# A change to a kernel

A Trainium2 kernel in Tile for eight cores. Each change is traced through the code before it is run; then its result is given, and at the end why.

## The inputs

From the reference program:

~~~python
D_MODEL = 1024
BATCH = 1
SEQ = 1024
DEPTH = 1
HEAD_DIM = 64
D_MIX = 2 * D_MODEL
A_HEADS = D_MIX // 4 // HEAD_DIM
A_WIDTH = A_HEADS * HEAD_DIM
A_PATTERNS = ((128, 1), (512, 4), (2048, 16))
B_WIDTH = D_MIX // 2
B_HEADS = B_WIDTH // HEAD_DIM
B_GROUPS = 2
B_STATE = 128
B_CONV = 4
B_CHUNK = 128
C_HEADS = D_MIX // 4 // HEAD_DIM
C_KV_HEADS = 2
C_REP = C_HEADS // C_KV_HEADS
C_WIDTH = C_HEADS * HEAD_DIM
C_KV_WIDTH = C_KV_HEADS * HEAD_DIM
C_WINDOW = 128
BAND_BLOCK = 128
NORM_EPS = 1e-6
A_COLS = 4 * A_WIDTH
B_CONV_CH = B_WIDTH + 2 * B_GROUPS * B_STATE
B_COLS = B_WIDTH + B_CONV_CH + B_HEADS
C_COLS = 2 * C_WIDTH + 2 * C_KV_WIDTH
IN_COLS = A_COLS + B_COLS + C_COLS
kernel_name = "hymba_dilated_ssd_sinkswa_trunk"
_drawn_inputs = setup_float32
def setup_float32(seed: int = 0) -> dict:
    key = jax.random.key(0)
    ks = jax.random.split(key, 16)
    f32 = jnp.float32
    x = jax.random.normal(ks[0], (BATCH, SEQ, D_MODEL), f32)
    c = jax.random.normal(ks[1], (BATCH, D_MODEL), f32)
    ada_w = jax.random.normal(ks[2], (DEPTH, D_MODEL, 3 * D_MODEL), f32) * (0.5 * D_MODEL ** -0.5)
    ada_b = jax.random.normal(ks[3], (DEPTH, 3 * D_MODEL), f32) * 0.02
    pre_norm_w = 1.0 + 0.02 * jax.random.normal(ks[4], (DEPTH, D_MODEL), f32)
    post_norm_w = 1.0 + 0.02 * jax.random.normal(ks[5], (DEPTH, D_MODEL), f32)
    w_in = jax.random.normal(ks[6], (DEPTH, D_MODEL, IN_COLS), f32) * D_MODEL ** -0.5
    conv_w = jax.random.normal(ks[7], (DEPTH, B_CONV, B_CONV_CH), f32) * B_CONV ** -0.5
    conv_b = 0.02 * jax.random.normal(ks[8], (DEPTH, B_CONV_CH), f32)
    dt0 = jnp.exp(jax.random.uniform(ks[9], (DEPTH, B_HEADS), f32,
                                     math.log(1e-3), math.log(1e-1)))
    dt_bias = dt0 + jnp.log(-jnp.expm1(-dt0))
    a_log = jnp.log(jax.random.uniform(ks[10], (DEPTH, B_HEADS), f32, 1.0, 16.0))
    d_skip = 1.0 + 0.02 * jax.random.normal(ks[11], (DEPTH, B_HEADS), f32)
    ssm_norm_w = 1.0 + 0.02 * jax.random.normal(ks[12], (DEPTH, B_WIDTH), f32)
    sinks = 0.5 * jax.random.normal(ks[13], (DEPTH, C_HEADS), f32)
    w_out = jax.random.normal(ks[14], (DEPTH, D_MIX, D_MODEL), f32) * D_MIX ** -0.5
    return {"x": x, "c": c, "ada_w": ada_w, "ada_b": ada_b, "pre_norm_w": pre_norm_w,
            "post_norm_w": post_norm_w, "w_in": w_in, "conv_w": conv_w, "conv_b": conv_b,
            "dt_bias": dt_bias, "a_log": a_log, "d_skip": d_skip, "ssm_norm_w": ssm_norm_w,
            "sinks": sinks, "w_out": w_out}
def setup_float32(seed=0):
    import zlib
    import numpy as np
    out = dict(_drawn_inputs(seed))
    spreads = {}
    factors = {'pre_norm_w': 6.903,
     'post_norm_w': 22.452,
     'conv_b': 64.0,
     'd_skip': 200.0,
     'ssm_norm_w': 200.0,
     'sinks': 200.0}
    for name, (base, spread) in spreads.items():
        noise = np.random.default_rng([zlib.crc32(name.encode()), seed]).standard_normal(out[name].shape)
        drawn = base * np.exp(spread * noise) if base else spread * noise
        out[name] = __import__('jax').numpy.asarray(drawn.astype(out[name].dtype))
    for name, factor in factors.items():
        out[name] = (out[name] * factor).astype(out[name].dtype)
    return out
def setup_inputs():
    return {k: jnp.asarray(v).astype(jnp.bfloat16) for k, v in setup_float32(0).items()}
~~~

## The kernel

This version passes the check below. Parts that the changes do not touch are left out, as marked.

~~~python
import math
import ml_dtypes
import numpy as np
# ... lines 4 to 9 stand in the diff
BF = mybir.dt.bfloat16
F32 = mybir.dt.float32
ET = mybir.EngineType
AXES = ("core_a", "core_b", "hbm")
GROUPS = [list(range(8))]
LN2 = math.log(2.0)
NEG = -1e30
EPS = 1e-6
CA, CZB, CX, CDT, CQ = 0, 2048, 3072, 4608, 4624
def input_shard_spec():
    return {"ada_w": (None, None, AXES), "ada_b": (None, AXES)}
def _consts():
    p = np.arange(128)[:, None]
    f = np.arange(128)[None, :]
    ident = (p == f).astype(np.float32)
# ... lines 25 to 38 left out
    main = np.concatenate([ident, u, v, cbm, e0, ones], 1)
# ... lines 40 to 50 left out
def kernel(tc, ins, outs):
    nc = tc.nc
    x, c, w_in, w_out = ins["x"], ins["c"], ins["w_in"], ins["w_out"]
    out = outs[0]
    te, ve, sc, gp, sy = nc.tensor, nc.vector, nc.scalar, nc.gpsimd, nc.sync
    main_np, mask_np, cm_np, rm_np = _consts()
    d_main = nc.inline_tensor(main_np, name="k_main")
    d_mask = nc.inline_tensor(mask_np, name="k_mask")
    d_cm = nc.inline_tensor(cm_np, name="k_cm")
    d_rm = nc.inline_tensor(rm_np, name="k_rm")
    W = w_in[0]
    with (
        tc.sbuf_pool(name="sb", bufs=1) as sb,
        tc.sbuf_pool(name="wk", bufs=2) as wk,
        tc.psum_pool(name="ps", bufs=2) as ps,
        tc.manual_schedule(engines={ET.PE, ET.SP}),
    ):
        def psS(dt=F32):
            return ps.tile([128, 1024 if dt == F32 else 2048], dt, name="psS", tag="S")
        def psT():
            return ps.tile([128, 1024], BF, name="psT", tag="T")
        def psM():
            return ps.tile([128, 512], F32, name="psM", tag="M")
# ... lines 74 to 86 stand in the diff
        sc.dma_start(xh[:], x[0].rearrange("(b p) n -> b p n", p=128)[bass.ds((pa + 7) % 8, 1), 125:128, :].rearrange("b p n -> (b p) n"))
        kmain = sb.tile([128, 768], BF, name="kmain")
        sy.dma_start(kmain[:], d_main[:, :])
        ident, U, V = kmain[:, 0:128], kmain[:, 128:256], kmain[:, 256:384]
        CBM, E0, ONES = kmain[:, 384:512], kmain[:, 512:640], kmain[:, 640:768]
        adab = sb.tile([1, 384], BF, name="adab")
        sy.dma_start(adab[:], ins["ada_b"][:, :])
# ... lines 94 to 117 stand in the diff
        cth = sb.tile([128, 8], F32, name="cth")
        sc.activation(cth[:], cps[:, 0:8], ACT.Tanh, scale=0.5)
        cact = sb.tile([128, 8], BF, name="cact")
        ve.scalar_tensor_tensor(cact[:], cth[:], 1.0, cps[:, 0:8], ALU.add, ALU.mult)
# ... lines 122 to 134 stand in the diff
        ve.tensor_tensor_reduce(junk2[0:3, :], xh[:], xh[:], 1.0, 0.0, ALU.mult, ALU.add, ssq[0:3, 1:2])
        ms = sb.tile([128, 2], F32, name="ms")
# ... lines 137 to 153 stand in the diff
        mc = psM()
        for k in range(16):
            te.matmul(mc[:, k : k + 1], aflat[:, 128 * k : 128 * k + 128], oneb[:, 0:1], start=True, stop=True)
        modc = sb.tile([128, 16], F32, name="modc")
# ... lines 158 to 200 stand in the diff
        sy.dma_start(pwb[:], ins["post_norm_w"][0].partition_broadcast(128))
        sink = sb.tile([128, 8], BF, name="sink")
        sy.dma_start(sink[:], ins["sinks"][0].partition_broadcast(128))
# ... lines 204 to 209 stand in the diff
        gp.memset(KT[64:128, :], 0.0)
        VA = sb.tile([128, 8, 65], BF, name="VA")
        gp.memset(VA[:, :, 64:65], 2.0)
        szA = sb.tile([128, 8, 64], BF, name="szA")
        yA = sb.tile([128, 8, 64], BF, name="yA")
        def A_qk(hf):
            t = psM()
            for k in range(8):
                te.matmul(t[:], wqk[:, k, :], hv[:, 4 * hf : 4 * hf + 4, k, :], start=k == 0, stop=k == 7)
            s = slice(512 * hf, 512 * hf + 512)
            sc.activation(QT[0:64, s], t[0:64, :], ACT.Copy, scale=0.125 / LN2)
            ve.tensor_copy(KT[0:64, s], t[64:128, :])
        def A_vz(hf):
            t = psM()
            for b in range(4):
                for k in range(8):
                    te.matmul(t[:, 128 * b : 128 * b + 128], hv[:, 4 * hf + b, k, :], wvz[:, k, :], start=k == 0, stop=k == 7)
            tv = t[:].rearrange("p (b n) -> p b n", b=4)
            ve.tensor_copy(VA[:, 4 * hf : 4 * hf + 4, 0:64], tv[:, :, 0:64])
            th = wk.tile([128, 4, 64], F32, name="thA")
            sc.activation(th[:], tv[:, :, 64:128], ACT.Tanh, scale=0.5)
            ve.scalar_tensor_tensor(szA[:, 4 * hf : 4 * hf + 4, :], th[:], 1.0, tv[:, :, 64:128], ALU.add, ALU.mult)
        pv = ve.partition_id()
        hP = sb.tile([128, 8, 128], BF, name="hP")
        def C_prev():
# ... lines 235 to 242 stand in the diff
        ve.scalar_tensor_tensor(dn[:], du[:], -1.0, du[:], ALU.mult, ALU.max)
        de = sb.tile([128, 16], F32, name="de")
        sc.activation(de[:], dn[:], ACT.Exp, scale=-1.0)
        dl = sb.tile([128, 16], F32, name="dl")
        sc.activation(dl[:], de[:], ACT.Ln, bias=1.0)
        dt = sb.tile([128, 16], F32, name="dt")
        ve.scalar_tensor_tensor(dt[:], du[:], 0.0, dl[:], ALU.max, ALU.add)
        av = sb.tile([128, 16], F32, name="av")
        sc.activation(av[:], bc16[:, 1, :], ACT.Exp)
        dta = sb.tile([128, 16], F32, name="dta")
        ve.scalar_tensor_tensor(dta[:], dt[:], -1.0, av[:], ALU.mult, ALU.mult)
# ... lines 254 to 258 left out
        ve.tensor_scalar(dth[:], dt[:], 0.5, None, ALU.mult)
# ... lines 260 to 262 left out
        def B_cum():
            tcs = psM()
            for j, m in enumerate((V, U, ONES)):
                te.matmul(tcs[:, 16 * j : 16 * j + 16], m, dhi[:], start=True, stop=False)
                te.matmul(tcs[:, 16 * j : 16 * j + 16], m, dlo[:], start=False, stop=True)
            sc.activation(ecs[:], tcs[:, 0:32], ACT.Exp)
            ve.tensor_copy(atot[:], tcs[0:1, 32:48])
            with tc.collective(replica_groups=GROUPS, shared_outs=[aall[:]], sems=1) as cl:
                inc = cl.remote_dma_broadcast_einops(aall[:], atot[:], remote_sem=cl.sems[0], repeat="R p f -> S p R f")
                cl.wait_inc(cl.sems[0], inc, acquire=[aall[:]])
        diag = sb.tile([128, 48, 128], BF, name="diag", tag="diag")
        for j in range(4):
            gp.affine_select(
                diag[:, 12 * j : 12 * j + 12, :],
                cw[:, 8 + 12 * j : 20 + 12 * j].unsqueeze(2).to_broadcast([128, 12, 128]),
# ... lines 278 to 280 left out
                base=0,
                channel_multiplier=1,
            )
        xb = sb.tile([128, 12, 132], BF, name="xb")
        xs2 = sb.tile([128, 12, 128], BF, name="xs2")
        def xbc_proj(j):
# ... lines 287 to 294 stand in the diff
                ve.tensor_copy(dst, src)
            else:
                sc.copy(dst, src)
        def conv(j):
            t = psM()
            for b in range(4):
                m = 4 * j + b
                o = t[:, 128 * b : 128 * b + 128]
                te.matmul(o, brow[:, 128 * m : 128 * m + 128], E0, start=True, stop=False)
                for tap in range(4):
                    te.matmul(o, diag[:, 12 * tap + m, :], xb[:, m, tap : tap + 128], start=False, stop=tap == 3)
            th = wk.tile([128, 512], F32, name="thB")
            sc.activation(th[:], t[:], ACT.Tanh, scale=0.5)
            ve.scalar_tensor_tensor(
                xs2[:, 4 * j : 4 * j + 4, :].rearrange("p b n -> p (b n)"), th[:], 1.0, t[:], ALU.add, ALU.mult
# ... lines 310 to 312 left out
        xdt = sb.tile([128, 1024], BF, name="xdt", tag="xdt")
        xde = sb.tile([128, 1024], BF, name="xde", tag="xde")
        xd = sb.tile([128, 1024], BF, name="xd", tag="xd")
        st = sb.tile([128, 1024], BF, name="st", tag="st")
        stall = sb.tile([128, 8, 1024], BF, name="stall")
        bc = lambda col: col.unsqueeze(2).to_broadcast([128, 16, 64])
        v3 = lambda t: t[:].rearrange("p (h d) -> p h d", h=16)
        def states():
            tb = psT()
            for g in range(2):
                te.transpose(tb[:, 128 * g : 128 * g + 128], xs2[:, 8 + g, :], ident)
            sc.copy(btok[:], tb[:, 0:256])
            tx = psT()
# ... lines 326 to 334 left out
        def states_mm():
# ... lines 336 to 342 left out
            with tc.collective(replica_groups=GROUPS, shared_outs=[stall[:]], sems=1) as cl:
                inc = cl.remote_dma_broadcast_einops(stall[:], st[:], remote_sem=cl.sems[0], repeat="R p f -> S p R f")
                cl.wait_inc(cl.sems[0], inc, acquire=[stall[:]])
        Ablk = {}
        def A_s(i):
            n = 128 * (i + 1)
            t = psS()
            for o in range(0, n, 512):
                m = min(512, n - o)
                te.matmul(t[:, o : o + m], QT[:, 128 * i : 128 * i + 128], KT[:, o : o + m], start=True, stop=True)
            s = wk.tile([128, 1024], F32, name="sA")
            mx = wk.tile([128, 1], F32, name="mxA")
            ve.tensor_tensor_reduce(s[:, 0:n], t[:, 0:n], kmask[:, 1024 - n :], -LN2, 3e38, ALU.add, ALU.min, mx[:])
            p = wk.tile([128, 1024], BF, name="pA", tag="pA")
            sc.activation(p[:, 0:n], s[:, 0:n], ACT.Exp, bias=mx[:], scale=-1.0)
            Ablk[i] = p
        def A_t(i):
            n = 128 * (i + 1)
            p = Ablk[i]
            t = psT()
            for j in range(i + 1):
                te.transpose(t[:, 128 * j : 128 * j + 128], p[:, 128 * j : 128 * j + 128], ident)
            pt = wk.tile([128, 1024], BF, name="ptA", tag="tmR", bufs=3)
            if i % 2:
                ve.tensor_copy(pt[:, 0:n], t[:, 0:n])
            else:
                sc.copy(pt[:, 0:n], t[:, 0:n])
            Ablk[i] = pt
        def A_pv(i):
            pt = Ablk[i]
            t = psM()
            for j in range(i + 1):
                te.matmul(t[:, 0:65], pt[:, 128 * j : 128 * j + 128], VA[:, j, :], start=j == 0, stop=j == i)
            r = wk.tile([128, 1], F32, name="rA")
            ve.reciprocal(r[:], t[:, 64:65])
            ve.scalar_tensor_tensor(yA[:, i, :], t[:, 0:64], r[:], szA[:, i, :], ALU.mult, ALU.mult)
        yAll = sb.tile([128, 8, 64], BF, name="yAll")
        def A_send():
            with tc.collective(replica_groups=GROUPS, shared_outs=[yAll[:]], sems=1) as cl:
                inc = cl.remote_dma_broadcast_einops(yAll[:], yA[:], remote_sem=cl.sems[0], rearrange="R p S f -> S p R f")
                cl.wait_inc(cl.sems[0], inc, acquire=[yAll[:]])
        qc = sb.tile([128, 512], BF, name="qc")
        kc = sb.tile([128, 4, 256], BF, name="kc")
        gp.memset(kc[:], 0.0)
# ... lines 387 to 393 stand in the diff
        lC = sb.tile([128, 8], F32, name="lC")
        yC = sb.tile([128, 512], BF, name="yC")
        def C_q():
            t = psM()
            for b in range(4):
                for k in range(8):
                    te.matmul(t[:, 128 * b : 128 * b + 128], wc[:, k, 128 * b : 128 * b + 128], hw(k), start=k == 0, stop=k == 7)
            sc.activation(qc[:], t[:], ACT.Copy, scale=0.125)
        def C_kv():
            t = psM()
            for k in range(8):
                te.matmul(t[:, 0:128], wc[:, k, 1024:1152], hP[:, k, :], start=k == 0, stop=k == 7)
            for k in range(8):
                te.matmul(t[:, 128:256], wc[:, k, 1024:1152], hw(k), start=k == 0, stop=k == 7)
            for kv in range(2):
                for a in range(2):
                    src = t[64 * kv : 64 * kv + 64, 0:256]
                    dst = kc[64 * a : 64 * a + 64, 2 * kv + a, :]
                    (ve.tensor_copy if a else sc.copy)(dst, src)
            t = psM()
            for b in range(2):
                for k in range(8):
                    te.matmul(t[:, 128 * b : 128 * b + 128], hw(k) if b else hP[:, k, :], wc[:, k, 1152:1280], start=k == 0, stop=k == 7)
            ve.tensor_copy(vc[:].rearrange("p b n -> p (b n)"), t[:, 0:256])
        def C_z():
            t = psM()
            for k in range(8):
                te.matmul(t[:], hw(k), wc[:, k, 512:1024], start=k == 0, stop=k == 7)
            th = wk.tile([128, 512], F32, name="thB")
            sc.activation(th[:], t[:], ACT.Tanh, scale=0.5)
            ve.scalar_tensor_tensor(szC[:], th[:], 1.0, t[:], ALU.add, ALU.mult)
        def C_s(q):
            t = psS()
            for j in range(4):
                h = 4 * q + j
                te.matmul(t[:, 256 * j : 256 * j + 256], qc[:, 128 * (h // 2) : 128 * (h // 2) + 128], kc[:, 2 * q + h % 2, :], start=True, stop=True)
            for j in range(4):
                h = 4 * q + j
                ve.tensor_tensor_reduce(sC[:, h, :], t[:, 256 * j : 256 * j + 256], cmk[:], -1.0, 3e38, ALU.add, ALU.min, nmC[:, h : h + 1])
            s4 = slice(4 * q, 4 * q + 4)
            ve.scalar_tensor_tensor(nmC[:, s4], sink[:, s4], -1.0, nmC[:, s4], ALU.mult, ALU.min)
            for j in range(4):
                h = 4 * q + j
                sc.activation(pC[:, h, :], sC[:, h, :], ACT.Exp, bias=nmC[:, h : h + 1], scale=-1.0, accum_out=lC[:, h : h + 1])
        def C_t(q):
            t = psT()
            for j in range(4):
                for b in range(2):
                    te.transpose(t[:, 128 * (2 * j + b) : 128 * (2 * j + b) + 128], pC[:, 4 * q + j, 128 * b : 128 * b + 128], ident)
            dst = ptC[:, 8 * q : 8 * q + 8, :].rearrange("p b n -> p (b n)")
            (ve.tensor_copy if q else sc.copy)(dst, t[:])
        def C_pv():
            t = psM()
            for h in range(8):
                for b in range(2):
                    te.matmul(t[:, 64 * h : 64 * h + 64], ptC[:, 2 * h + b, :], vc[:, b, 64 * (h // 4) : 64 * (h // 4) + 64], start=b == 0, stop=b == 1)
            es = sb.tile([128, 8], F32, name="esC")
            ve.tensor_tensor(es[:], sink[:], nmC[:], ALU.add)
            sc.activation(es[:], es[:], ACT.Exp)
            ve.tensor_tensor(lC[:], lC[:], es[:], ALU.add)
# ... lines 454 to 456 left out
            ve.scalar_tensor_tensor(
                o[:].rearrange("p (h d) -> p h d", h=8), t[:].rearrange("p (h d) -> p h d", h=8), 0.5,
                rl[:].unsqueeze(2).to_broadcast([128, 8, 64]), ALU.mult, ALU.mult,
            )
            ve.tensor_tensor(yC[:], o[:], szC[:], ALU.mult)
        szB = sb.tile([128, 1024], BF, name="szB")
        def B_z(g):
            t = psM()
            for k in range(8):
                te.matmul(t[:], hw(k), wz[:, k, 512 * g : 512 * g + 512], start=k == 0, stop=k == 7)
# ... lines 467 to 473 stand in the diff
            ve.tensor_copy(d32[:, 0, :], dhi[:])
            ve.tensor_copy(d32[:, 1, :], dlo[:])
            for h in range(16):
                ve.tensor_scalar(VDh[:, h, :], V, d32[:, 0, h : h + 1], None, ALU.mult)
                gp.tensor_scalar(VDl[:, h, :], V, d32[:, 1, h : h + 1], 1.0, ALU.mult, ALU.mult)
        def B_seg(g):
            t = psS()
            for q in range(2):
                hs = slice(8 * g + 4 * q, 8 * g + 4 * q + 4)
                o = t[:, 512 * q : 512 * q + 512]
                te.matmul(o, U, VDh[:, hs, :].rearrange("p h l -> p (h l)"), start=True, stop=False)
                te.matmul(o, U, VDl[:, hs, :].rearrange("p h l -> p (h l)"), start=False, stop=True)
            sc.activation(dec[:, 8 * g : 8 * g + 8, :].rearrange("p h l -> p (h l)"), t[:], ACT.Exp)
        def B_cb():
            t = psM()
            for g in range(2):
                te.matmul(t[:, 128 * g : 128 * g + 128], xs2[:, 8 + g, :], xs2[:, 10 + g, :], start=True, stop=True)
            ve.tensor_tensor(cbm[:], t[:, 0:256].rearrange("p (g l) -> p g l", g=2), CBM.unsqueeze(1).to_broadcast([128, 2, 128]), ALU.mult)
            for g in range(2):
                d = dec[:, 8 * g : 8 * g + 8, :]
                ve.tensor_tensor(d, d, cbm[:, g : g + 1, :].to_broadcast([128, 8, 128]), ALU.mult)
        coef = sb.tile([128, 8, 16], F32, name="coef")
        def B_coef():
            t = psM()
            te.matmul(t[:, 0:128], one[:], aall[:].rearrange("p r h -> p (r h)"), start=True, stop=True)
            am = sb.tile([128, 8, 16], F32, name="am")
            ve.tensor_tensor(am[:], t[:, 0:128].rearrange("p (r h) -> p r h", r=8), rm[:, 0:8].unsqueeze(2).to_broadcast([128, 8, 16]), ALU.mult)
            ve.memset(coef[:, 7, :], 0.0)
            for r in range(6, -1, -1):
                ve.tensor_tensor(coef[:, r, :], coef[:, r + 1, :], am[:, r + 1, :], ALU.add)
            sc.activation(coef[:], coef[:], ACT.Exp)
# ... lines 505 to 517 stand in the diff
        sq = sb.tile([128, 2], F32, name="sqB")
        rb = sb.tile([128, 2], F32, name="rB")
        def B_diag(g):
            td_ = psM()
            s = slice(512 * g, 512 * g + 512)
            te.matmul(td_[:], ident, xd[:, s], start=True, stop=False, skip_group_check=True)
            for h in range(8 * g, 8 * g + 8):
                te.matmul(td_[:, 64 * (h % 8) : 64 * (h % 8) + 64], dec[:, h, :], xdt[:, 64 * h : 64 * h + 64], start=False, stop=h % 8 == 7, skip_group_check=True)
            return td_
        def B_gate(g, td_):
            s = slice(512 * g, 512 * g + 512)
            to = Boff["t"]
            ve.tensor_tensor(
                t1[:, s].rearrange("p (h d) -> p h d", h=8), to[:, s].rearrange("p (h d) -> p h d", h=8),
                ecs[:, 8 * g : 8 * g + 8].unsqueeze(2).to_broadcast([128, 8, 64]), ALU.mult,
            )
            ve.tensor_tensor(t1[:, s], t1[:, s], td_[:], ALU.add)
            ve.tensor_tensor(t1[:, s], t1[:, s], szB[:, s], ALU.mult)
            jk = wk.tile([128, 512], F32, name="thB")
            sc.activation(jk[:], t1[:, s], ACT.Square, accum_out=sq[:, g : g + 1])
            ve.tensor_scalar(sq[:, g : g + 1], sq[:, g : g + 1], 1.0 / 512, 4 * EPS, ALU.mult, ALU.add)
            gp.tensor_tensor(rb[:, g : g + 1], sq[:, g : g + 1], mhalf[:, 0:1], ALU.pow)
# ... lines 540 to 566 stand in the diff
        wload(wz, 0, 512, CZB)
        wload(wz, 512, 1024, CZB + 512)
# ... lines 569 to 604 stand in the diff
        A_send()
        wo_a = sb.tile([128, 8, 1024], BF, name="wo_a", tag="wc")
        wo_b = sb.tile([128, 8, 1024], BF, name="wo_b", tag="hT")
        wo = lambda k: (wo_a if k < 8 else wo_b)[:, k % 8, :]
        wo_v = w_out[0].rearrange("(k p) n -> p k n", p=128)
        for i in (3, 0, 1, 2):
            sy.dma_start((wo_a if i < 2 else wo_b)[:, 4 * (i % 2) : 4 * (i % 2) + 4, :], wo_v[:, 4 * i : 4 * i + 4, :])
        yT = sb.tile([128, 16, 128], BF, name="yT", tag="xn")
        def y_t(src, k0, n, cp):
            t = psT()
            for b in range(n):
                te.transpose(t[:, 128 * b : 128 * b + 128], src[:, 128 * b : 128 * b + 128], ident)
            cp(yT[:, k0 : k0 + n, :].rearrange("p k n -> p (k n)"), t[:, 0 : 128 * n])
        def y_o(k0, n, first=False, last=False):
# ... lines 619 to 660 stand in the diff
~~~

## The check

Each version is built for the chip and then run in the instruction-level simulator with its race detector on. The run must end, and the outputs must be finite and agree with the reference within bounds. A version can fail by a data race, a semaphore race, a deadlock, NaN or inf, wrong values, a read of memory that it has not written, or a refusal by the build. The simulator fills memory that was never written with NaN and refuses most reads of bytes that still belong to an earlier tile. Tile gives a tile its slot at its first write; tiles of one tag take their slots in the order in which the code first writes them, while other ready work may be reordered; a deadlock over slots is found when the kernel is built.

## Change 1, to the kernel above

~~~diff
--- before.py
+++ after.py
@@ -4,6 +4,8 @@
 import concourse.bass as bass
 import concourse.tile as tile
 from concourse import mybir
+from concourse.libnrt import PhysicalAddress
+from concourse.replica_groups import get_dma_mask_from_physical, logical_to_physical_core_id
 ACT = mybir.ActivationFunctionType
 ALU = mybir.AluOpType
 AX = mybir.AxisListType
@@ -74,13 +76,25 @@
         def after(d, *insts):
             for i in insts:
                 tc.add_manual_dep(d.ins, i.ins.name, mybir.DependencyInfo(mybir.DependencyClass.Sync, mybir.DependencyReason.DATA), reason="queue order")
-        pa = sc.partition_id()
+        front = tc.manual_schedule(engines={ET.DVE, ET.Activation, ET.Pool})
+        front.__enter__()
         crow = sb.tile([1, 1024], BF, name="crow", tag="xd")
         sy.dma_start(crow[:], c[:, :])
         ada = sb.tile([128, 8, 384], BF, name="ada", tag="ada")
         ada_v = ins["ada_w"][0].rearrange("(k p) n -> p k n", p=128)
         for i in range(2):
             sy.dma_start(ada[:, 4 * i : 4 * i + 4, :], ada_v[:, 4 * i : 4 * i + 4, :])
+        oneb = sb.tile([1, 128], BF, name="oneb")
+        ve.memset(oneb[:], 1.0)
+        one = sb.tile([1, 128], F32, name="one")
+        ve.memset(one[:], 1.0)
+        mhalf = sb.tile([128, 8], F32, name="mhalf")
+        ve.memset(mhalf[:], -0.5)
+        ssq = sb.tile([128, 2], F32, name="ssq")
+        ve.memset(ssq[:], 1.0)
+        warm = sb.tile([1, 1], F32, name="warm")
+        sc.activation(warm[:], one[:, 0:1], ACT.Tanh)
+        pa = sc.partition_id()
         xo = sb.tile([128, 1024], BF, name="xo")
         sc.dma_start(xo[:], x[0, bass.ds(pa * 128, 128), :])
         xh = sb.tile([3, 1024], BF, name="xh", tag="xde")
@@ -94,24 +108,16 @@
         rows = sb.tile([56, 128], BF, name="rows")
         sy.dma_start(rows[0:8, :], ins["pre_norm_w"][0].rearrange("(a b) -> a b", b=128))
         sy.dma_start(rows[8:56, :], ins["conv_w"][0].rearrange("t (k p) -> (t k) p", p=128))
+        wx = sb.tile([128, 8, 1552], BF, name="wx", tag="wx")
+        def wload(t, lo, hi, col):
+            return sy.dma_start(t[:, :, lo:hi], W[:, col : col + hi - lo].rearrange("(k p) n -> p k n", p=128))
+        wload(wx, 1152, 1552, CX + 1152)
         pid = sy.partition_id()
         rm = sb.tile([128, 24], F32, name="rm")
         sy.dma_start(rm[:], d_rm[bass.ds(pid, 1), :].rearrange("a b -> (a b)").partition_broadcast(128))
         bc16 = sb.tile([128, 3, 16], BF, name="bc16")
         for j, n in enumerate(("dt_bias", "a_log", "d_skip")):
             sy.dma_start(bc16[:, j, :], ins[n][0].partition_broadcast(128))
-        wx = sb.tile([128, 8, 1552], BF, name="wx", tag="wx")
-        def wload(t, lo, hi, col):
-            return sy.dma_start(t[:, :, lo:hi], W[:, col : col + hi - lo].rearrange("(k p) n -> p k n", p=128))
-        wload(wx, 1152, 1552, CX + 1152)
-        one = sb.tile([1, 128], F32, name="one")
-        ve.memset(one[:], 1.0)
-        oneb = sb.tile([1, 128], BF, name="oneb")
-        ve.memset(oneb[:], 1.0)
-        mhalf = sb.tile([128, 8], F32, name="mhalf")
-        ve.memset(mhalf[:], -0.5)
-        ssq = sb.tile([128, 2], F32, name="ssq")
-        ve.memset(ssq[:], 1.0)
         cps = psM()
         for k in range(8):
             te.matmul(cps[:, k : k + 1], crow[:, 128 * k : 128 * k + 128], oneb[:, 0:1], start=True, stop=True)
@@ -122,13 +128,6 @@
         mps = psM()
         for k in range(8):
             te.matmul(mps[0:1, 0:384], cact[:, k : k + 1], ada[:, k, :], start=k == 0, stop=k == 7)
-        mrow = sb.tile([1, 384], BF, name="mrow")
-        mrow_i = ve.scalar_tensor_tensor(mrow[:], mps[0:1, 0:384], 0.5, adab[:], ALU.mult, ALU.add)
-        arow = sb.tile([1, 8, 384], BF, name="arow", tag="VDD")
-        with tc.collective(replica_groups=GROUPS, shared_outs=[arow[:]], sems=1) as cl:
-            inc = cl.remote_dma_broadcast_einops(arow[:], mrow[:], remote_sem=cl.sems[0], repeat="R p f -> S p R f")
-            cl.wait_inc(cl.sems[0], inc, acquire=[arow[:]])
-        aflat = arow[:].rearrange("p r f -> p (r f)")
         junk = wk.tile([128, 1024], BF, name="junk", tag="pA")
         sc.activation(junk[:], xo[:], ACT.Square, accum_out=ssq[:, 0:1])
         junk2 = wk.tile([128, 1024], BF, name="junk", tag="pA")
@@ -137,17 +136,25 @@
         ve.tensor_scalar(ms[:], ssq[:], 1.0 / 1024, EPS, ALU.mult, ALU.add)
         rstd = sb.tile([128, 2], F32, name="rstd")
         gp.tensor_tensor(rstd[:], ms[:], mhalf[:, 0:2], ALU.pow)
+        mrow = sb.tile([1, 384], BF, name="mrow")
+        mrow_i = ve.scalar_tensor_tensor(mrow[:], mps[0:1, 0:384], 0.5, adab[:], ALU.mult, ALU.add)
+        arow = sb.tile([1, 8, 384], BF, name="arow", tag="VDD")
+        with tc.collective(replica_groups=GROUPS, shared_outs=[arow[:]], sems=1) as cl:
+            inc = cl.remote_dma_broadcast_einops(arow[:], mrow[:], remote_sem=cl.sems[0], repeat="R p f -> S p R f")
+            cl.wait_inc(cl.sems[0], inc, acquire=[arow[:]])
+        aflat = arow[:].rearrange("p r f -> p (r f)")
         xn = sb.tile([128, 1024], BF, name="xn", tag="xn")
+        xhn = sb.tile([3, 1024], BF, name="xhn", tag="xdt")
         ve.tensor_scalar(xn[:], xo[:], rstd[:, 0:1], None, ALU.mult)
-        xhn = sb.tile([3, 1024], BF, name="xhn", tag="xdt")
-        sc.activation(xhn[:], xh[:], ACT.Copy, scale=rstd[0:3, 1:2])
-        t0 = psT()
-        te.transpose(t0[:, 0:56], rows[:, :], ident[0:56, 0:56])
+        ve.tensor_scalar(xhn[:], xh[:], rstd[0:3, 1:2], None, ALU.mult)
+        t0 = psM()
+        t0b = t0[:].bitcast(BF)
+        te.transpose(t0b[:, 0:56], rows[:, :], ident[0:56, 0:56])
         cw = sb.tile([128, 56], BF, name="cw")
-        sc.copy(cw[:], t0[:, 0:56])
-        xT = psT()
+        sc.copy(cw[:], t0b[:, 0:56])
+        xT = [psT(), psT()]
         for k in range(8):
-            te.transpose(xT[:, 128 * k : 128 * k + 128], xn[:, 128 * k : 128 * k + 128], ident)
+            te.transpose(xT[k // 4][:, 128 * (k % 4) : 128 * (k % 4) + 128], xn[:, 128 * k : 128 * k + 128], ident)
         xhT = psS(BF)
         for k in range(8):
             te.transpose(xhT[:, 4 * k : 4 * k + 3], xhn[:, 128 * k : 128 * k + 128], ident[0:3, 0:3])
@@ -158,43 +165,45 @@
         ve.tensor_copy(modc[:], mc[:, 0:16])
         gcol = sb.tile([128, 8], F32, name="gcol")
         ve.scalar_tensor_tensor(gcol[:], modc[:, 8:16], 1.0, cw[:, 0:8], ALU.add, ALU.mult)
+        tg = psS()
+        for h in range(2):
+            te.matmul(tg[:, 512 * h : 512 * h + 512], oneb[:], aflat[:, 2048 + 512 * h : 2560 + 512 * h], start=True, stop=True)
         hown = sb.tile([128, 8, 128], BF, name="hown")
         hO = sb.tile([128, 8, 132], BF, name="hO")
-        for k in range(8):
-            src = xT[:, 128 * k : 128 * k + 128]
-            if k % 2 == 0:
-                sc.activation(hown[:, k, :], src, ACT.Identity, bias=modc[:, k : k + 1], scale=gcol[:, k : k + 1])
-            else:
-                ve.tensor_scalar(hown[:, k, :], src, gcol[:, k : k + 1], modc[:, k : k + 1], ALU.mult, ALU.add)
+        for k in range(4):
+            sc.activation(hown[:, k, :], xT[0][:, 128 * k : 128 * k + 128], ACT.Identity, bias=modc[:, k : k + 1], scale=gcol[:, k : k + 1])
+            ve.tensor_scalar(hown[:, 4 + k, :], xT[1][:, 128 * k : 128 * k + 128], gcol[:, 4 + k : 5 + k], modc[:, 4 + k : 5 + k], ALU.mult, ALU.add)
         hh = sb.tile([128, 8, 3], F32, name="hh")
         b3 = lambda t: t.unsqueeze(2).to_broadcast([128, 8, 3])
         ve.tensor_tensor(hh[:], xhT[:, 0:32].rearrange("p (k n) -> p k n", n=4)[:, :, 0:3], b3(gcol[:]), ALU.mult)
         ve.tensor_tensor(hh[:], hh[:], b3(modc[:, 0:8]), ALU.add)
         ve.tensor_scalar(hO[:, :, 1:4], hh[:], rm[:, 16:17], None, ALU.mult)
-        for i in range(2):
-            hcopy = ve.tensor_copy(hO[:, 4 * i : 4 * i + 4, 4:132], hown[:, 4 * i : 4 * i + 4, :])
+        hcopies = [ve.tensor_copy(hO[:, 4 * i : 4 * i + 4, 4:132], hown[:, 4 * i : 4 * i + 4, :]) for i in (1, 0)]
         hT = sb.tile([128, 8, 1024], BF, name="hT", tag="hT")
         with tc.collective(replica_groups=GROUPS, shared_outs=[hT[:]], sems=1) as cl:
             inc = cl.remote_dma_broadcast_einops(hT[:], hown[:].rearrange("p k t -> p (k t)"), remote_sem=cl.sems[0], repeat="R p f -> S p R f")
             cl.wait_inc(cl.sems[0], inc, acquire=[hT[:]])
         hv = hT[:].rearrange("p r (k t) -> p r k t", k=8)
-        d = wload(wx, 768, 1152, CX + 768)
+        KORD = (4, 0, 5, 1, 6, 2, 7, 3)
+        front.__exit__(None, None, None)
+        brow = sb.tile([128, 1536], BF, name="brow")
+        gp.memset(brow[:], 0.0)
+        d = sy.dma_start(brow[0:1, :], ins["conv_b"][:, :])
         after(d, mrow_i)
+        wload(wx, 768, 1152, CX + 768)
         wload(wx, 0, 384, CX)
         wload(wx, 384, 768, CX + 384)
-        brow = sb.tile([128, 1536], BF, name="brow", tag="gate")
-        gp.memset(brow[:], 0.0)
-        sy.dma_start(brow[0:1, :], ins["conv_b"][:, :])
         wqk = sb.tile([128, 8, 128], BF, name="wqk")
         wvz = sb.tile([128, 8, 128], BF, name="wvz")
         for t, j, base in ((wqk, 0, 0), (wqk, 64, 512), (wvz, 0, 1024), (wvz, 64, 1536)):
-            sy.dma_start(
+            d = sy.dma_start(
                 t[:, :, j : j + 64],
                 W[:, bass.ds(pid * 64 + base, 64)].rearrange("(k p) n -> p k n", p=128),
             )
+            if base == 0:
+                after(d, *hcopies)
         kmask = sb.tile([128, 1024], BF, name="kmask")
-        d = sy.dma_start(kmask[:], d_mask[:, :])
-        after(d, hcopy)
+        sy.dma_start(kmask[:], d_mask[:, :])
         cmk = sb.tile([128, 256], BF, name="cmk")
         sy.dma_start(cmk[:], d_cm[bass.ds(pid, 1), :, :].rearrange("a p f -> p (a f)"))
         pwb = sb.tile([128, 1024], BF, name="pwb")
@@ -204,6 +213,9 @@
         wc = sb.tile([128, 8, 1280], BF, name="wc", tag="wc")
         wload(wc, 0, 512, CQ)
         wload(wc, 1024, 1280, CQ + 1024)
+        gate = sb.tile([128, 1024], F32, name="gate")
+        sc.copy(gate[:], tg[:])
+        gp.tensor_tensor(gate[:], gate[:], pwb[:], ALU.mult)
         QT = sb.tile([128, 1024], BF, name="QT")
         KT = sb.tile([128, 1024], BF, name="KT")
         gp.memset(QT[64:128, :], 0.0)
@@ -235,8 +247,8 @@
             ve.tensor_copy(hP[:].unsqueeze(1), hv[:, bass.ds((pv + 7) % 8, 1), :, :])
         hw = lambda k: hown[:, k, :]
         td = psM()
-        for k in range(8):
-            te.matmul(td[:, 0:16], hw(k), wx[:, k, 1536:1552], start=k == 0, stop=k == 7)
+        for k in KORD:
+            te.matmul(td[:, 0:16], hw(k), wx[:, k, 1536:1552], start=k == 4, stop=k == 3)
         du = sb.tile([128, 16], F32, name="du")
         ve.tensor_tensor(du[:], td[:, 0:16], bc16[:, 0, :], ALU.add)
         dn = sb.tile([128, 16], F32, name="dn")
@@ -287,8 +299,8 @@
             t = psM()
             for b in range(3):
                 m = 3 * j + b
-                for k in range(8):
-                    te.matmul(t[:, 131 * b : 131 * b + 131], wx[:, k, 128 * m : 128 * m + 128], hO[:, k, 1:132], start=k == 0, stop=k == 7)
+                for k in KORD:
+                    te.matmul(t[:, 131 * b : 131 * b + 131], wx[:, k, 128 * m : 128 * m + 128], hO[:, k, 1:132], start=k == 4, stop=k == 3)
             dst = xb[:, 3 * j : 3 * j + 3, 0:131]
             src = t[:, 0:393].rearrange("p (b n) -> p b n", b=3)
             if j % 2:
@@ -387,7 +399,7 @@
         vc = sb.tile([128, 2, 128], BF, name="vc")
         szC = sb.tile([128, 512], BF, name="szC")
         sC = sb.tile([128, 8, 256], F32, name="sC", tag="ada")
-        ppC = sb.tile([128, 2, 2048], BF, name="ppC", tag="diag")
+        ppC = sb.tile([128, 3, 2048], BF, name="ppC", tag="diag")
         pC = ppC[:, 0].rearrange("p (h n) -> p h n", h=8)
         ptC = ppC[:, 1].rearrange("p (h n) -> p h n", h=16)
         nmC = sb.tile([128, 8], F32, name="nmC")
@@ -467,7 +479,8 @@
             th = wk.tile([128, 512], F32, name="thB")
             sc.activation(th[:], t[:], ACT.Tanh, scale=0.5)
             ve.scalar_tensor_tensor(szB[:, 512 * g : 512 * g + 512], th[:], 1.0, t[:], ALU.add, ALU.mult)
-        VDD = lambda: sb.tile([128, 3, 16, 128], BF, name="VDD", tag="VDD")
+        VDD = sb.tile([128, 3, 16, 128], BF, name="VDD", tag="VDD")
+        VDh, VDl, dec = VDD[:, 0], VDD[:, 1], VDD[:, 2]
         cbm = sb.tile([128, 2, 128], BF, name="cbm")
         def B_vd():
             d32 = sb.tile([128, 2, 16], F32, name="d32")
@@ -505,13 +518,20 @@
             ve.tensor_tensor(coef[:], coef[:], rm[:, 8:16].unsqueeze(2).to_broadcast([128, 8, 16]), ALU.mult)
         yB = sb.tile([128, 1024], BF, name="yB", tag="xtok")
         Boff = {}
+        def B_pre():
+            for j, r in enumerate((0, 1)):
+                tm = ppC[:, 2, 1024 * j : 1024 * j + 1024]
+                gp.tensor_tensor(tm.rearrange("p (h d) -> p h d", h=16), stall[:, r, :].rearrange("p (h d) -> p h d", h=16), bc(coef[:, r, :]), ALU.mult)
+                Boff[r] = tm
         def B_off(r):
             if r == 0:
                 Boff["t"] = psS()
             to = Boff["t"]
-            tm = wk.tile([128, 1024], BF, name="tmR", tag="tmR", bufs=3)
-            eng = gp if r % 3 == 2 else ve
-            eng.tensor_tensor(v3(tm), stall[:, r, :].rearrange("p (h d) -> p h d", h=16), bc(coef[:, r, :]), ALU.mult)
+            if r in Boff:
+                tm = Boff[r]
+            else:
+                tm = wk.tile([128, 1024], BF, name="tmR", tag="tmR", bufs=3)
+                ve.tensor_tensor(v3(tm), stall[:, r, :].rearrange("p (h d) -> p h d", h=16), bc(coef[:, r, :]), ALU.mult)
             for g in range(2):
                 te.matmul(to[:, 512 * g : 512 * g + 512], xs2[:, 10 + g, :], tm[:, 512 * g : 512 * g + 512], start=r == 0, stop=r == 6, skip_group_check=True)
         t1 = sb.tile([128, 1024], F32, name="t1", tag="t1")
@@ -540,27 +560,21 @@
             ve.scalar_tensor_tensor(yB[:, s], t1[:, s], rb[:, g : g + 1], nwb[:, s], ALU.mult, ALU.mult)
         xbc_proj(3)
         xbc_proj(2)
+        B_vd()
         B_cum()
         xbc_proj(0)
         conv(2)
         xbc_proj(1)
+        B_seg(0)
         conv(0)
+        B_seg(1)
         conv(1)
+        B_cb()
         states()
         A_qk(0)
         states_mm()
         A_qk(1)
-        A_vz(0)
-        A_vz(1)
         C_prev()
-        tg = psS()
-        for h in range(2):
-            te.matmul(tg[:, 512 * h : 512 * h + 512], oneb[:], aflat[:, 2048 + 512 * h : 2560 + 512 * h], start=True, stop=True)
-        gate = sb.tile([128, 1024], F32, name="gate", tag="gate")
-        ve.tensor_tensor(gate[:], tg[:], pwb[:], ALU.mult)
-        VDD = VDD()
-        VDh, VDl, dec = VDD[:, 0], VDD[:, 1], VDD[:, 2]
-        B_vd()
         d = wload(wc, 512, 1024, CQ + 512)
         after(d, *late)
         wz = sb.tile([128, 8, 1024], BF, name="wz", tag="wx")
@@ -569,36 +583,39 @@
         nwb = sb.tile([128, 1024], BF, name="nwb")
         sy.dma_start(nwb[:], ins["ssm_norm_w"][0].partition_broadcast(128))
         A_s(7)
-        C_q()
+        A_vz(0)
+        B_coef()
         A_s(6)
-        C_kv()
+        A_vz(1)
         A_t(7)
         A_s(5)
-        C_s(0)
+        C_q()
+        A_t(6)
         A_pv(7)
-        A_t(6)
-        C_z()
         A_s(4)
+        C_kv()
         A_t(5)
         A_pv(6)
+        C_s(0)
+        A_s(3)
+        A_t(4)
+        A_pv(5)
+        B_pre()
+        C_z()
         C_s(1)
-        A_s(3)
-        A_pv(5)
-        A_t(4)
+        A_s(2)
+        A_t(3)
+        A_pv(4)
         C_t(0)
-        A_s(2)
+        A_s(1)
         B_z(0)
-        A_pv(4)
-        A_t(3)
-        A_s(1)
-        C_t(1)
         A_t(2)
         A_pv(3)
+        C_t(1)
         A_s(0)
+        A_pv(2)
+        A_t(1)
         B_z(1)
-        A_t(1)
-        A_pv(2)
-        C_pv()
         A_t(0)
         A_pv(1)
         A_pv(0)
@@ -619,42 +636,60 @@
             for k in range(k0, k0 + n):
                 for h in range(2):
                     te.matmul(po[:, 512 * h : 512 * h + 512], yT[:, k, :], wo(k)[:, 512 * h : 512 * h + 512], start=first and k == k0, stop=last and k == k0 + n - 1, skip_group_check=True)
-        B_seg(0)
-        B_seg(1)
-        B_cb()
-        B_coef()
+        B_off(0)
+        B_off(1)
+        C_pv()
+        for r in range(2, 7):
+            B_off(r)
+        for g in range(2):
+            B_gate(g, B_diag(g))
         po = psS()
         y_t(yC[:], 12, 4, sc.copy)
-        for r in range(7):
-            B_off(r)
-            if 2 <= r < 6:
-                y_o(10 + r, 1, first=r == 2)
-        tds = [B_diag(0), B_diag(1)]
-        B_gate(0, tds[0])
+        y_o(12, 4, first=True)
         y_t(yAll[:].rearrange("p r f -> p (r f)"), 0, 4, sc.copy)
-        B_gate(1, tds[1])
         y_o(0, 4)
         y_t(yB[:, 0:512], 4, 4, sc.copy)
         y_o(4, 4)
         y_t(yB[:, 512:1024], 8, 4, ve.tensor_copy)
         y_o(8, 4, last=True)
         s2 = sb.tile([128, 2], F32, name="s2")
+        fin = sb.tile([128, 1024], F32, name="fin", tag="t1")
         for h in range(2):
+            s = slice(512 * h, 512 * h + 512)
             jk = wk.tile([128, 512], F32, name="thB")
-            sc.activation(jk[:], po[:, 512 * h : 512 * h + 512], ACT.Square, accum_out=s2[:, h : h + 1])
+            sc.activation(jk[:], po[:, s], ACT.Square, accum_out=s2[:, h : h + 1])
+        for h in (1, 0):
+            s = slice(512 * h, 512 * h + 512)
+            ve.tensor_tensor(fin[:, s], po[:, s], gate[:, s], ALU.mult)
         s1 = sb.tile([128, 1], F32, name="s1")
         ve.tensor_tensor(s1[:], s2[:, 0:1], s2[:, 1:2], ALU.add)
         ve.tensor_scalar(s1[:], s1[:], 1.0 / 1024, EPS, ALU.mult, ALU.add)
         ro = sb.tile([128, 1], F32, name="ro")
         gp.tensor_tensor(ro[:], s1[:], mhalf[:, 0:1], ALU.pow)
-        fin = sb.tile([128, 1024], F32, name="fin", tag="t1")
-        ob = sb.tile([128, 1024], BF, name="ob", tag="st")
+        ob = sb.tile([128, 2, 512], BF, name="ob", tag="st")
+        oall = sb.tile([128, 2, 8, 512], BF, name="oall", tag="wx")
         for h in range(2):
             s = slice(512 * h, 512 * h + 512)
-            ve.scalar_tensor_tensor(fin[:, s], po[:, s], ro[:], gate[:, s], ALU.mult, ALU.mult)
-            ve.tensor_tensor(ob[:, s], fin[:, s], xo[:, s], ALU.add)
-        oall = sb.tile([128, 8, 1024], BF, name="oall", tag="wx")
-        with tc.collective(replica_groups=GROUPS, shared_outs=[oall[:]], sems=1) as cl:
-            inc = cl.remote_dma_broadcast_einops(oall[:], ob[:], remote_sem=cl.sems[0], repeat="R p f -> S p R f")
-            cl.wait_inc(cl.sems[0], inc, acquire=[oall[:]])
-        sy.dma_start(out[0].rearrange("(r p) n -> p r n", p=128), oall[:])
+            ve.scalar_tensor_tensor(ob[:, h, :], fin[:, s], ro[:], xo[:, s], ALU.mult, ALU.add)
+        with tc.collective(replica_groups=GROUPS, shared_outs=[oall[:]], sems=2) as cl:
+            for arm in tc.SwitchCoreId([ET.Pool]):
+                me, base = arm.logical % 8, arm.logical - arm.logical % 8
+                root = PhysicalAddress.from_phys(logical_to_physical_core_id(base % 128, arm.node_id_4), node_id=arm.node_id_4)
+                if me:
+                    for h in range(2):
+                        cl.remote_dma(
+                            oall[:, h, me, :], ob[:, h, :], remote_sem=cl.sems[h], pid=root.pnc, routing_id=root.rid,
+                            dma_engine_mask=get_dma_mask_from_physical(arm.pa.phys, root.phys),
+                        )
+                else:
+                    cl.wait_entry_barrier(synchronizes=[oall[:]])
+                    for h in range(2):
+                        n = 0
+                        for r in range(1, 8):
+                            p = logical_to_physical_core_id((base + r) % 128, arm.node_id_4)
+                            n += bin(get_dma_mask_from_physical(p, root.phys)).count("1")
+                        cl.wait_inc(cl.sems[h], n, acquire=[oall[:, h]])
+        ov = out[0].rearrange("(r p) (h n) -> p h r n", p=128, h=2)
+        sy.dma_start(out[0, 0:128, :], ob[:].rearrange("p h n -> p (h n)"))
+        for h in range(2):
+            sy.dma_start(ov[:, h, 1:8, :], oall[:, h, 1:8, :])
~~~

### Trace

1. Hunks in order.
- Imports: `PhysicalAddress`, `get_dma_mask_from_physical`, `logical_to_physical_core_id`.
- Front: DVE, Activation and Pool become manually ordered until `front.__exit__`. Memsets move up, `warm` is new, `pa` moves down.
- `wx` columns 1152:1552 load earlier. `mrow` and the `arow` collective move behind `rstd`.
- `xhn` goes to DVE, `t0` to tag M, `xT` becomes two T tiles, `tg` is computed early in tag S.
- `hown` is split 0-3 on ACT, 4-7 on DVE. `KORD` reorders k. `brow` and `gate` no longer share a tag; `gate` is an ACT copy, then a Pool multiply.
- `ppC` grows to three planes; `VDD` becomes a tile at once.
- `B_pre` fills `ppC[:, 2]`. The middle and tail orders change.
- The final broadcast becomes a gather on the first core, with two semaphores and three output DMAs.

2. New early operands. `ve.memset(one[:], 1.0)` precedes `sc.activation(warm[:], one[:, 0:1], ACT.Tanh)`. `ve.memset(ssq[:], 1.0)` precedes both accumulations, so `ms` reads initialised entries for partitions 3-127. `oneb` precedes the `cps` matmuls. `xhn` takes `rstd[0:3, 1:2]`, a float32 per-partition scalar, which VectorE accepts. Sources exist under their names.

3. Can the manual front block itself? Pool runs `rstd`, the `arow` exchange, the `hT` exchange. `rstd` needs `ms`, from `xo` and `xh`, loaded on the ACT queue ahead of `cth`. `mrow` needs `mps` and `adab`, both earlier. `arow` feeds `mc`, then `modc`, then `gcol`, which also needs `cw` from `rows`, an earlier SP load. `hown` then feeds `hT`. Nothing waits on later work. `brow`'s memset may stand behind the `hT` wait, delaying SP at the `conv_b` load, but `hT` needs none of the loads behind it.

4. PSUM tag M has two slots: `cps`, `mps`, `t0`, `mc`, `td`. `t0` takes the slot of `cps` after `cact`; `mc` takes `mps` after `mrow`, and `mrow` precedes `arow`, which `mc` needs; `td` follows `cw`. `t0[:].bitcast(BF)` is 1024 bf16 wide, and the transpose fills columns 0:56, an even unit-step run, where the Trainium skill's PSUM page says each element lands at its own address.

5. `xT[k // 4]`: k=0 goes to tile 0, column 0; k=3 to column 384; k=7 to tile 1, column 384. Readers use `xT[0]` for 0-3 and `xT[1]` for 4-7, and both are made before the ACT/DVE split, which now works in different banks.

6. Tag S: `xhT`, `tg`, `B_seg(0)`, `B_seg(1)`, then `A_s(7)`. `B_seg(1)` needs a free slot: `tg`'s is released by `sc.copy(gate[:], tg[:])`, which waits only on `tg`. The Pool multiply reads `gate` and `pwb`, both SBUF, so Pool touches no PSUM. `arow` shares tag VDD with `VDD`: its last reader is `tg`, earlier on PE than any `B_seg`, so `B_vd` gets the slot.

7. `KORD` is (4,0,5,1,6,2,7,3), with `start=k == 4` first and `stop=k == 3` last; all eight appear once. In `xbc_proj` the three groups share a bank, but each closes before the next `start`, and cleared bits leave finished data.

8. `ppC`: 3·2048·2 = 12288 bytes, and `diag` is 48·128·2 = 12288, so the slot does not grow. Its first write is in `C_s(0)`, after `conv(1)`. `B_pre` follows `B_coef` and the `stall` exchange, and fills columns 0:1024 and 1024:2048 of plane 2. `B_off(0)` sets `Boff["t"]`, finds key 0; trip 1 finds key 1; trips 2 to 6 take `tmR`. Stop falls at r=6.

9. Do the softmax slots lock? Tag `pA` has two: A_s(7), A_s(6), A_t(7), A_s(5), A_t(6), A_s(4), A_t(5), ending A_s(0), A_t(1), A_t(0). At most two are live. `ptA` has three slots: A_t(7), A_t(6), A_pv(7), A_t(5), A_pv(6); end A_pv(2), A_t(1), A_t(0), A_pv(1), A_pv(0). Never above two. `VA` is complete before A_pv(7), as both `A_vz` stand earlier.

10. `B_seg` reads `VDh` after `B_vd`; `B_cb` reads `xs2` 8-11, written by `conv(2)`, and masks `dec` after both exponentials. `B_coef` waits for `aall`, sent in `B_cum` much earlier.

11. Space: `brow` adds 3072 bytes and `warm` 32. The printed work tiles come to 2048+4096+8192+4096+6144+128 = 24704. The printed persistent tags, at 32-byte padding, total about 184832, giving 209536 against about 208 KiB. Remaining: about 3,300. Tiles defined in left-out lines but visible by use (`ecs` 128, `atot` 64, `aall` 512, `btok` 512, `dhi`/`dlo` 64, `dth` 64, `rl` 32) take 1376; `o` takes 1024 or 2048 if it has its own slot. The result is 2400 or 3424, the first inside the limit but tight. Further unseen tiles cannot be counted, so this is a risk, not a finding.

12. Output sum: `y_o` runs k = 12-15 with start at 12, then 0-3, 4-7, 8-11 with stop at 11. All sixteen enter once. `po` follows `to` in tag S. `fin` shares tag `t1` and is written after the gates. `ob = fin*ro + xo` equals the old arithmetic `po*gate*ro + xo`. Each operation has at most one PSUM input.

13. Gather: on core `me`, both halves go to `oall[:, h, me, :]` on the root with `cl.sems[h]`. The root adds mask bit counts for r=1..7 per half, using the same pair `(p, root.phys)` as the sender, and acquires `oall[:, h]`. Each semaphore counts one half, so one half cannot satisfy the other's wait. The root calls `wait_entry_barrier`; how senders are held is the builder's, not shown. Root rows 0:128 come from `ob`, rows 128:1024 from slots 1-7; slot 0 is neither written nor read.

14. Does a non-root core read stale bytes? The DMAs from `oall[:, h, 1:8, :]` stand outside the switch, so cores 1-7 run them without receiving anything. Their slot holds bytes once written by `wz` (16384 bytes, the size of `oall`), so they need not be NaN. `shared_outs=[oall[:]]` declares the tile written by the collective on every core, so the slot passes to `oall` after `wz` is released. Their `out` is not the result, rows 0:128 included. Whether that is refused or compared is not decided by a printed line; the `root` construction is consistent with only the first core's output counting.

15. Weighing. No race, slot cycle or arithmetic change was found through the front, the reorderings or the tail on the root. The riskiest new access is the `oall` read on non-root cores (G if ownership is tracked per delivered byte, F if every core's output is compared); on the root it is closed by `cl.wait_inc(cl.sems[h], n, acquire=[oall[:, h]])`. Second is the narrow space margin. The forecast is a pass, with real doubt at the gather.

Verdict before the run: it passes the check (chance of passing: 60 in 100).

### Result

The version read memory that it had not written, or went out of bounds.

~~~text
concourse.bass_interp.WorkerFailure: Worker process crashed during simulation: 6 (exit code 1), 8 (exit code 1)
Worker 6 raised RuntimeError: Attempt to read data for sbuf tensor oall_1262 (id: 167) accessed memory that's potentially conflicting with
- wz_653 (line 580, id: 99)
(The other workers' errors are in this exception's `raised`, and on stderr.)
~~~

## Trying a fix

Step 14 raised this fault and left it open: worker 6 reads `oall_1262` over bytes still held by `wz_653`. A repair must give slots 1 to 7 a local write on cores without deliveries; a memset before the collective does so on every core, keeping the gather.

~~~diff
--- before.py
+++ after.py
@@ -669,4 +669,5 @@
         ob = sb.tile([128, 2, 512], BF, name="ob", tag="st")
         oall = sb.tile([128, 2, 8, 512], BF, name="oall", tag="wx")
+        ve.memset(oall[:], 0.0)
         for h in range(2):
             s = slice(512 * h, 512 * h + 512)
~~~

The memset takes the slot after `B_z(1)` has read `wz`, so each later output DMA reads bytes of `oall`. It adds no space. On the root the collective's entry must order it before the peers' writes, as it must for the old slot; elsewhere the DMA must stay ordered behind it through the join. Cores 1 to 7 output finite zeros in rows 128:1024, which fails if their outputs are compared. Those two doubts weigh most. Chance of passing: 73 in 100.

The patched version passed the check.

The pass confirms that a local write of `oall` before the collective cures the refused read, with the gather kept. It was not run on a chip. The forecast's "each later output DMA reads bytes of `oall`" is false: the DMA to `out[0, 0:128, :]` reads `ob`. Zeros in rows 128:1024 of cores 1 to 7 were accepted, so those rows are not compared. The memset also fills slot 0, which nothing reads. The forecast's "A repair must give slots 1 to 7 a local write" is too strict: issuing the two reads of `oall` on the root alone would also remove the refused read. The memset brings cores 1 to 7 no results; it gives their read a tile that was written, and so it quiets the check.

## Why change 1 failed

The check's rule decides: most reads of bytes that still belong to an earlier tile are refused, and this one is. With `me` nonzero the arm only sends to `root.pnc`, and a declaration in `shared_outs` delivers no bytes. Before the change the broadcast filled all eight slices on every core.

On a chip those DMAs would likely only copy old weights into outputs that the accepted zeros show are not used: not run. The objection is the checker's.

The trace in hindsight. Step 14 asked the right question, but its "`shared_outs=[oall[:]]` declares the tile written by the collective on every core, so the slot passes to `oall`" settles only the slot: the message shows that on worker 6 the bytes still belonged to `wz`. The output DMAs stand outside the switch, and the check's rule on an earlier tile's bytes is printed, so the failure could be had before the run. The remark that the bytes "need not be NaN" is true but beside the point, since ownership decides. Step 15 named G as possible and then set it below a pass.

Step 3 reads `wait_inc` loosely when it puts `brow`'s memset behind "the `hT` wait": by default `wait_inc` executes nothing and holds no engine, so on Pool the memset can stand behind the send but not behind that `wait_inc`. That no cycle arises still holds. Step 13 holds for the root: `wait_inc` keeps the root's later reads of the acquired halves behind their counts. In the patched version the memset precedes the collective, and the run reported no race between it and the arrivals.

Step 11's work tiles do sum to 24704, and space was not refused.

To carry over. When a broadcast becomes a gather to one core, check on each non-receiving core who writes the landing tile before any read left outside the switch, above all if its tag's slot held an earlier tile.
